# A change to a kernel

A Trainium2 kernel in Tile for eight cores. Each change is traced through the code before it is run; then its result is given, and at the end why.

## The inputs

From the reference program:

~~~python
D_MODEL = 1024
BATCH = 1
SEQ = 2048
DEPTH = 1
LRU_WIDTH = D_MODEL
LRU_BLOCKS = 16
LRU_BLOCK_W = LRU_WIDTH // LRU_BLOCKS
CONV_WIDTH = 4
LRU_C = 8.0
HEAD_DIM = 64
N_Q_HEADS = 16
N_KV_HEADS = 2
GQA_GROUP = N_Q_HEADS // N_KV_HEADS
ATTN_WIDTH = N_Q_HEADS * HEAD_DIM
KV_WIDTH = N_KV_HEADS * HEAD_DIM
WINDOW = 128
BLOCK = 128
IN_WIDTH = 2 * LRU_WIDTH + ATTN_WIDTH + 2 * KV_WIDTH
MIX_WIDTH = LRU_WIDTH + ATTN_WIDTH
D_FF = 4 * D_MODEL
EPS = 1e-6
NEG_INF = -1e30
kernel_name = "hymba_rglru_swa_sink_hybrid"
_drawn_inputs = setup_float32
def setup_float32(seed: int = 0) -> dict:
    key = jax.random.key(0)
    ks = jax.random.split(key, 24)
    f32 = jnp.float32
    def nrm(k, shape, scale):
        return jax.random.normal(k, shape, f32) * scale
    def gain(k, n):
        return jnp.ones((DEPTH, n), f32) + 0.02 * jax.random.normal(k, (DEPTH, n), f32)
    x = jax.random.normal(ks[0], (BATCH, SEQ, D_MODEL), f32)
    base = jax.random.uniform(ks[9], (DEPTH, LRU_WIDTH), f32, minval=0.9, maxval=0.999)
    s = base ** (1.0 / LRU_C)
    lru_lambda = jnp.log(s) - jnp.log1p(-s)
    return {
        "x": x,
        "norm_mix_g": gain(ks[1], D_MODEL),
        "w_in": nrm(ks[2], (DEPTH, D_MODEL, IN_WIDTH), D_MODEL ** -0.5),
        "conv_w": nrm(ks[3], (DEPTH, CONV_WIDTH, LRU_WIDTH), CONV_WIDTH ** -0.5),
        "conv_b": nrm(ks[4], (DEPTH, LRU_WIDTH), 0.02),
        "w_gate_a": nrm(ks[5], (DEPTH, LRU_BLOCKS, LRU_BLOCK_W, LRU_BLOCK_W), LRU_BLOCK_W ** -0.5),
        "b_gate_a": nrm(ks[6], (DEPTH, LRU_WIDTH), 0.02),
        "w_gate_x": nrm(ks[7], (DEPTH, LRU_BLOCKS, LRU_BLOCK_W, LRU_BLOCK_W), LRU_BLOCK_W ** -0.5),
        "b_gate_x": nrm(ks[8], (DEPTH, LRU_WIDTH), 0.02),
        "lru_lambda": lru_lambda,
        "attn_sinks": nrm(ks[10], (DEPTH, N_Q_HEADS), 0.5),
        "lru_out_g": gain(ks[11], LRU_WIDTH),
        "attn_out_g": gain(ks[12], ATTN_WIDTH),
        "w_out": nrm(ks[13], (DEPTH, MIX_WIDTH, D_MODEL), MIX_WIDTH ** -0.5),
        "norm_mlp_g": gain(ks[14], D_MODEL),
        "w_mlp_up": nrm(ks[15], (DEPTH, D_MODEL, D_FF), D_MODEL ** -0.5),
        "w_mlp_down": nrm(ks[16], (DEPTH, D_FF, D_MODEL), D_FF ** -0.5),
        "norm_final_g": jnp.ones((D_MODEL,), f32) + 0.02 * jax.random.normal(ks[17], (D_MODEL,), f32),
    }
def setup_float32(seed=0):
    import zlib
    import numpy as np
    out = dict(_drawn_inputs(seed))
    spreads = {}
    factors = {'b_gate_a': 8.0,
     'b_gate_x': 8.0,
     'attn_sinks': 8.0,
     'lru_out_g': 5.394,
     'attn_out_g': 5.409,
     'norm_mlp_g': 3.805,
     'norm_final_g': 2.88}
    for name, (base, spread) in spreads.items():
        noise = np.random.default_rng([zlib.crc32(name.encode()), seed]).standard_normal(out[name].shape)
        drawn = base * np.exp(spread * noise) if base else spread * noise
        out[name] = __import__('jax').numpy.asarray(drawn.astype(out[name].dtype))
    for name, factor in factors.items():
        out[name] = (out[name] * factor).astype(out[name].dtype)
    return out
def setup_inputs():
    return {k: jnp.asarray(v).astype(jnp.bfloat16) for k, v in setup_float32(0).items()}
~~~

## The kernel

This version passes the check below. Lines that stand in the diff are not repeated here, as marked.

~~~python
from contextlib import ExitStack
import numpy as np
import concourse.bass as bass
import concourse.tile as tile
from concourse import mybir
from concourse.libnrt import (
    PhysicalAddress,
    get_dma_mask_from_physical,
    logical_to_physical_core_id,
)
BF = mybir.dt.bfloat16
F32 = mybir.dt.float32
I32 = mybir.dt.int32
ACT = mybir.ActivationFunctionType
ALU = mybir.AluOpType
AX = mybir.AxisListType
P = 128
NEG = -1e30
NC = 8
T = 256
CH = ("core_a", "core_b", "hbm")
def input_shard_spec():
    return {}
def _table():
    t = np.zeros((NC, P, 32), np.float32)
    for r in range(NC):
        t[r, :, 0] = 1.0 if r > 0 else 0.0
        for q in range(NC):
            t[r, :, 8 + q] = 1.0 if (0 < q < r) else 0.0
            t[r, :, 16 + q] = 1.0 if (q > 0 and q >= r) else 0.0
            t[r, :, 24 + q] = 1.0 if q < r else 0.0
    return t
def kernel(tc, ins, outs):
    nc = tc.nc
    out = outs[0]
    x = ins["x"]
    V, S, G, PE = nc.vector, nc.scalar, nc.gpsimd, nc.tensor
    groups = [list(range(8))]
    def after(dependent, dependency):
        tc.add_manual_dep(
            dependent.ins, dependency.ins.name,
            mybir.DependencyInfo(mybir.DependencyClass.NoSync, mybir.DependencyReason.DATA), reason="order",
        )
    pid = nc.partition_id(engines=[mybir.EngineType.SP])
    table = nc.inline_tensor(_table(), name="core_table")
    es_ = ExitStack()
    cp = es_.enter_context(tc.tile_pool(name="const", bufs=1))
    wp = es_.enter_context(tc.tile_pool(name="w", bufs=8))
    ps = es_.enter_context(tc.tile_pool(name="ps", bufs=2, space=bass.MemoryType.PSUM))
# ... lines 50 to 56 stand in the diff
    G.affine_select(out=ident[:], in_=onesf[:], pattern=[[1, P]], compare_op=ALU.is_equal, fill=0.0, base=0, channel_multiplier=-1)
    x_sb = cp.tile([P, 3, 1024], BF, name="x_sb")
    xo = x[0, bass.ds(pid * T, T), :].rearrange("(t p) d -> p t d", p=P)
    rowg = cp.tile([8, P], BF, name="rowg")
    nc.scalar.dma_start(out=rowg[:], in_=ins["norm_mix_g"][0, :].rearrange("(j p) -> j p", p=P))
    rows = cp.tile([64, P], BF, name="rows")
    nc.scalar.dma_start(out=rows[32:64, :], in_=ins["conv_w"][0].rearrange("k (j p) -> (k j) p", p=P))
    sk = cp.tile([P, 16], BF, name="sk")
    for i, n in enumerate(["lru_lambda", "conv_b", "b_gate_a", "b_gate_x"]):
        (nc.scalar if i < 2 else nc.gpsimd).dma_start(out=rows[i * 8 : i * 8 + 8, :], in_=ins[n][0, :].rearrange("(j p) -> j p", p=P))
    nc.gpsimd.dma_start(out=sk[:], in_=ins["attn_sinks"][0:1, :].to_broadcast([P, 16]))
    for t in range(2):
        nc.sync.dma_start(out=x_sb[:, 1 + t, :], in_=xo[:, t, :])
    hrow = (pid * T + (NC * T - P)) % (NC * T)
    nc.sync.dma_start(out=x_sb[:, 0, :], in_=x[0, bass.ds(hrow, P), :])
    pt = cp.tile([P, 32], F32, name="pt")
    nc.sync.dma_start(out=pt[:], in_=table[bass.ds(pid, 1), :, :].rearrange("o p c -> p (o c)"))
    w_in, w_out, w_up, w_dn = ins["w_in"][0], ins["w_out"][0], ins["w_mlp_up"][0], ins["w_mlp_down"][0]
    w_in_r = w_in.rearrange("(k p) e -> p k e", p=P)
    def wchunk():
        return wp.tile([P, 4096], BF, name="wc")
    def load_cols(src_r, c0):
        w = wchunk()
        wv = w[:].rearrange("p (k e) -> p k e", k=8)
        nc.sync.dma_start(out=wv, in_=src_r[:, :, c0 : c0 + 512])
        return wv
    def load_rows(src, r0):
        w = wchunk()
        wv = w[:].rearrange("p (k e) -> p k e", k=4)
# ... lines 86 to 93 stand in the diff
            nc.sync.dma_start(out=gw[two * 64 : two * 64 + 64, gi, :, two * 64 : two * 64 + 64], in_=src[two])
    wkv = cp.tile([P, 8, 256], BF, name="wkv")
    wg = [load_cols(w_in_r, 1024 + i * 512) for i in range(2)]
    nc.sync.dma_start(out=wkv[:], in_=w_in_r[:, :, 3072:3328])
    wq = [load_cols(w_in_r, 2048 + i * 512) for i in range(2)]
    rows2 = cp.tile([24, P], BF, name="rows2")
    for i, n in enumerate(["lru_out_g", "attn_out_g", "norm_mlp_g"]):
# ... lines 101 to 140 stand in the diff
    up = bp.tile([P, 32, T], BF, name="up")
    upf = up[:].rearrange("p m t -> p (m t)")
    dg = upf[:, 0:4096].rearrange("p (k j c) -> p k j c", k=4, j=8)
    xl = upf[:, 4096:6168].rearrange("p (j t) -> p j t", j=8)
# ... lines 145 to 435 stand in the diff
    wd = [load_rows(w_dn, i * 4) for i in range(8)]
    orow = out[0].rearrange("(r t p) d -> t p r d", r=8, t=2)
    is0 = pid == 0
    with tc.collective(replica_groups=groups, shared_outs=[g[:] for g in gath], sems=2) as col:
        for t in range(2):
            xg = op_.tile([P, 2, 512], F32, name=f"xg{t}")
            for dh in range(2):
                ds = slice(dh * 512, dh * 512 + 512)
                pw = ps.tile([P, 512], F32, name="pj", tag="pj", bufs=3)
                for k in range(32):
                    PE.matmul(pw[:], up[:, k, t * P : (t + 1) * P], wd[k // 4][:, k % 4, ds], start=(k == 0), stop=(k == 31))
                V.tensor_tensor(out=x1[:, t, ds], in0=pw[:], in1=x1[:, t, ds], op=ALU.add)
                jk2 = op_.tile([P, 512], BF, name=f"jk2{t}{dh}")
                S.activation(out=jk2[:], in_=x1[:, t, ds], func=ACT.Square, accum_out=stats[:, 12 + t * 2 + dh : 13 + t * 2 + dh])
                if dh == 0:
                    G.tensor_tensor(out=xg[:, 0, :], in0=x1[:, t, ds], in1=gfin[:, ds], op=ALU.mult)
            c = 12 + t * 2
            V.tensor_tensor(out=stats[:, c : c + 1], in0=stats[:, c : c + 1], in1=stats[:, c + 1 : c + 2], op=ALU.add)
            rstd_of(stats[:, c : c + 1], stats[:, 16 + t : 17 + t])
            S.activation(out=ob[t][:, 0:512], in_=xg[:, 0, :], func=ACT.Copy, scale=stats[:, 16 + t : 17 + t])
            V.scalar_tensor_tensor(out=ob[t][:, 512:1024], in0=x1[:, t, 512:1024], scalar=stats[:, 16 + t : 17 + t], in1=gfin[:, 512:1024], op0=ALU.mult, op1=ALU.mult)
            for arm in tc.SwitchCoreId([mybir.EngineType.Pool], n=256):
                rank = arm.logical % 8
                if rank == 0:
                    if t == 0:
                        col.wait_entry_barrier(synchronizes=[])
                    total = 0
                    for r in range(1, 8):
                        src = logical_to_physical_core_id(arm.logical + r, arm.node_id_4)
                        total += bin(get_dma_mask_from_physical(src, int(arm) % 128)).count("1")
                    col.wait_inc(col.sems[t], total, acquire=[gath[t][:]])
                    continue
                dst = logical_to_physical_core_id(arm.logical - rank, arm.node_id_4)
                pa = PhysicalAddress.from_phys(dst, node_id=arm.node_id_4)
                col.remote_dma(
                    gath[t][:, rank, :], ob[t][:], remote_sem=col.sems[t], pid=pa.pnc, routing_id=pa.rid,
                    dma_engine_mask=get_dma_mask_from_physical(int(arm) % 128, dst),
                )
            nc.sync.dma_start(out=orow[t][:, 0, :], in_=ob[t][:], cond=is0)
            nc.sync.dma_start(out=orow[t][:, 1:8, :], in_=gath[t][:, 1:8, :], cond=is0)
    es_.close()
~~~

## The check

Each version is built for the chip and then run in the instruction-level simulator with its race detector on. The run must end, and the outputs must be finite and agree with the reference within bounds. A version can fail by a data race, a semaphore race, a deadlock, NaN or inf, wrong values, a read of memory that it has not written, or a refusal by the build. The simulator fills memory that was never written with NaN and refuses most reads of bytes that still belong to an earlier tile. Tile gives a tile its slot at its first write; tiles of one tag take their slots in the order in which the code first writes them, while other ready work may be reordered; a deadlock over slots is found when the kernel is built. The race detector takes semaphore waits and drains, with what follows from them, as order. Queue order serves between TensorE's matmuls and transposes, except in the row-tile case below; on another engine it does not order a compute instruction's write after an earlier compute instruction's read, whatever the distance. It also counts as data races, when nothing orders them, two engines on one PSUM bank and 32-partition quadrant, reads included; two matmuls from different row tiles of one tiling mode into one bank and quadrant; and two Pool instructions in which different Q7 cores both read or both write the same 16 partitions, the cores being counted from each operand's start partition. A wait on an engine's compute instruction covers its earlier compute instructions. Most reads of SBUF or PSUM bytes last written under another tensor's name are refused, padding included.

## Change 1, to the kernel above

~~~diff
--- before.py
+++ after.py
@@ -50,7 +50,9 @@
     wz = cp.tile([P, 512], BF, name="wz")
     V.memset(wz[:], 0.0)
     onesf = cp.tile([P, P], F32, name="onesf")
-    V.memset(onesf[:], 1.0)
+    G.memset(onesf[:], 1.0)
+    gw = cp.tile([P, 2, 8, P], BF, name="gw")
+    V.memset(gw[:], 0.0)
     mhalf = cp.tile([P, 2], F32, name="mhalf")
     V.memset(mhalf[:], -0.5)
     ident = cp.tile([P, P], BF, name="ident")
@@ -86,8 +88,6 @@
         nc.sync.dma_start(out=wv, in_=src[r0 * P : (r0 + 4) * P, :].rearrange("(k p) e -> p k e", p=P))
         return wv
     wx = [load_cols(w_in_r, i * 512) for i in range(2)]
-    gw = cp.tile([P, 2, 8, P], BF, name="gw")
-    G.memset(gw[:], 0.0)
     for gi, n in enumerate(["w_gate_a", "w_gate_x"]):
         src = ins[n][0].rearrange("(j two) c d -> two c j d", two=2)
         for two in range(2):
@@ -101,40 +101,24 @@
         nc.sync.dma_start(out=rows2[i * 8 : i * 8 + 8, :], in_=ins[n][0, :].rearrange("(j p) -> j p", p=P))
     gfin = cp.tile([P, 1024], BF, name="gfin")
     nc.sync.dma_start(out=gfin[:], in_=ins["norm_final_g"].rearrange("(o d) -> o d", o=1).to_broadcast([P, 1024]))
-    warm = ps.tile([P, 512], F32, name="pj", tag="pj", bufs=3)
-    for i in range(11):
-        PE.matmul(warm[:], wz[:, 0:128], wz[:], start=True, stop=True)
-    zb = cp.tile([P, P], F32, name="zb")
-    V.memset(zb[:], 0.0)
-    c1 = cp.tile([P, P], BF, name="c1")
-    G.affine_select(out=c1[:], in_=zb[:], pattern=[[-1, P]], compare_op=ALU.is_ge, fill=NEG, base=0, channel_multiplier=1)
-    mpf = cp.tile([P, P], F32, name="mpf")
-    G.affine_select(out=mpf[:], in_=onesf[:], pattern=[[1, P]], compare_op=ALU.is_gt, fill=0.0, base=0, channel_multiplier=-1)
-    mp = cp.tile([P, 2, P], I32, name="mp")
-    V.tensor_copy(out=mp[:, 1, :], in_=mpf[:])
-    V.tensor_scalar(out=mp[:, 0, :], in0=mpf[:], scalar1=pt[:, 0:1], scalar2=None, op0=ALU.mult)
+    x1 = cp.tile([P, 2, 1024], F32, name="x1")
+    stats = cp.tile([P, 24], F32, name="stats")
+    gmx = cp.tile([P, 8], F32, name="gmx")
+    pv = cp.tile([P, 64], F32, name="pv")
+    lam, cb, ba, bx = [pv[:, i * 8 : i * 8 + 8] for i in range(4)]
+    cw = pv[:, 32:64]
+    pv2 = cp.tile([P, 24], F32, name="pv2")
+    g_lru, g_att, g_mlp = [pv2[:, i * 8 : i * 8 + 8] for i in range(3)]
+    half = cp.tile([P, 2, 8], F32, name="half")
+    cc = cp.tile([P, 8], F32, name="cc")
+    sp = cp.tile([P, 8], F32, name="sp")
     tiny = cp.tile([P, 1], F32, name="tiny")
     V.memset(tiny[:], 1e-30)
     onesb = cp.tile([P, 1], BF, name="onesb")
     V.memset(onesb[:], 1.0)
-    nsk = cp.tile([P, 16], F32, name="nsk")
-    V.tensor_scalar(out=nsk[:], in0=sk[:], scalar1=-1.0, scalar2=None, op0=ALU.mult)
-    dup = cp.tile([P, 2, 2, 64], BF, name="dup")
-    for g in range(2):
-        for r in range(2):
-            V.tensor_copy(out=dup[:, g, r, :], in_=ident[:, g * 64 : g * 64 + 64])
-    identf = cp.tile([P, P], F32, name="identf")
-    V.tensor_copy(out=identf[:], in_=ident[:])
-    gmx = cp.tile([P, 8], F32, name="gmx")
-    psr = ps.tile([P, 8], BF, name="tp", tag="tp")
-    PE.transpose(psr[:], rowg[:], ident[0:8, 0:8])
-    V.tensor_copy(out=gmx[:], in_=psr[:])
-    x1 = cp.tile([P, 2, 1024], F32, name="x1")
-    stats = cp.tile([P, 24], F32, name="stats")
-    junk = cp.tile([P, 1024], BF, name="junk")
-    def rstd_of(ssq, dst, n=1024, eps=1e-6, w=1):
-        V.tensor_scalar(out=dst, in0=ssq, scalar1=1.0 / n, scalar2=eps, op0=ALU.mult, op1=ALU.add)
-        return G.tensor_tensor(out=dst, in0=dst, in1=mhalf[:, 0:w], op=ALU.pow)
+    def rstd_of(ssq, dst, n=1024, eps=1e-6):
+        G.tensor_scalar(out=dst, in0=ssq, scalar1=1.0 / n, scalar2=eps, op0=ALU.mult, op1=ALU.add)
+        return G.tensor_tensor(out=dst, in0=dst, in1=mhalf[:, 0:1], op=ALU.pow)
     bp = es_.enter_context(tc.tile_pool(name="mlp", bufs=1))
     bp2 = es_.enter_context(tc.tile_pool(name="mlp2", bufs=2))
     hmT = bp.tile([P, 8, T], BF, name="hmT")
@@ -145,291 +129,417 @@
     kd = upf[:, 6168:6936].rearrange("p (g t) -> p g t", g=2)
     kT = upf[:, 6936:7320]
     vs = upf[:, 7320:7710].rearrange("p (b s d) -> p b s d", b=3, s=2)
+    V.memset(vs[:, :, :, 64:65], 1.0)
     es2 = ExitStack()
     ap_ = es2.enter_context(tc.tile_pool(name="acts", bufs=1))
     tp2 = es2.enter_context(tc.tile_pool(name="tmp", bufs=2))
     tp3 = es2.enter_context(tc.tile_pool(name="tmp3", bufs=3))
-    hnT = ap_.tile([P, 8, 384], BF, name="hnT")
-    for t in (1, 2, 0):
+    act = lambda name, shape, dt=BF: ap_.tile(shape, dt, name=name)
+    t2k = lambda name, shape=(P, 1024): tp2.tile(list(shape), BF, name=name, tag="t2k", bufs=4)
+    pj_ = lambda shape, dt=F32: ps.tile(shape, dt, name="pj", tag="pj", bufs=3)
+    tp_ = lambda shape, dt=F32: ps.tile(shape, dt, name="tp", tag="tp", bufs=2)
+    big_ = lambda shape: ps.tile(shape, F32, name="big", tag="big", bufs=3)
+    hnT = act("hnT", [P, 8, 384])
+    xc = act("xc", [P, 8, T])
+    gel = act("gel", [P, 8, T])
+    a_ = act("a_", [P, 8, T], F32)
+    v_ = act("v_", [P, 8, T])
+    bt = act("bt", [P, 8, T])
+    gx = act("gx", [P, 8, T])
+    sta = act("sta", [P, 8], F32)
+    s1 = act("s1", [P, 8], F32)
+    st = cp.tile([P, 2, 8], F32, name="st")
+    qT = act("qT", [P, 8, T])
+    ya = act("ya", [P, 2, 1024])
+    yaT = act("yaT", [P, 8, T])
+    glx = act("glx", [P, 8, P])
+    hlast = act("hlast", [P, 8], F32)
+    order = tc.manual_schedule(engines={mybir.EngineType.PE})
+    order.__enter__()
+    warm = pj_([P, 512])
+    def warmup(n, w=512):
+        for i in range(n):
+            PE.matmul(warm[:, 0:w], wz[:, 0:128], wz[:, 0:w], start=True, stop=True)
+    warmup(11)
+    psr = tp_([P, 8], BF)
+    PE.transpose(psr[:], rowg[:], ident[0:8, 0:8])
+    V.tensor_copy(out=gmx[:], in_=psr[:])
+    warmup(3)
+    def norm_in(t):
         ssq = tp3.tile([P, 2], F32, name="ssq")
+        jk = t2k("jk")
         if t == 2:
-            V.scalar_tensor_tensor(out=junk[:], in0=x_sb[:, t, :], scalar=1.0, in1=x_sb[:, t, :], op0=ALU.mult, op1=ALU.mult, accum_out=ssq[:, 0:1])
+            V.scalar_tensor_tensor(out=jk[:], in0=x_sb[:, t, :], scalar=1.0, in1=x_sb[:, t, :], op0=ALU.mult, op1=ALU.mult, accum_out=ssq[:, 0:1])
         else:
-            jk = tp2.tile([P, 1024], BF, name="jk", tag="t2k", bufs=4)
             S.activation(out=jk[:], in_=x_sb[:, t, :], func=ACT.Square, accum_out=ssq[:, 0:1])
         rstd_of(ssq[:, 0:1], ssq[:, 1:2])
         if t == 0:
-            V.tensor_mul(out=ssq[:, 1:2], in0=ssq[:, 1:2], in1=pt[:, 0:1])
+            G.tensor_mul(out=ssq[:, 1:2], in0=ssq[:, 1:2], in1=pt[:, 0:1])
         dr = tp2.tile([P, P], BF, name="dr")
         V.tensor_scalar(out=dr[:], in0=ident[:], scalar1=ssq[:, 1:2], scalar2=None, op0=ALU.mult)
         for kh in range(2):
-            pst = ps.tile([P, 4, P], F32, name="pj", tag="pj", bufs=3)
+            pst = pj_([P, 4, P])
             for k in range(4):
-                lastx = PE.matmul(pst[:, k, :], x_sb[:, t, (kh * 4 + k) * P : (kh * 4 + k + 1) * P], dr[:], start=True, stop=True)
-            V.tensor_tensor(
-                out=hnT[:, kh * 4 : kh * 4 + 4, t * P : (t + 1) * P], in0=pst[:],
-                in1=gmx[:, kh * 4 : kh * 4 + 4].unsqueeze(2).to_broadcast([P, 4, P]), op=ALU.mult,
-            )
-    pv = cp.tile([P, 64], F32, name="pv")
-    ps_rows = ps.tile([P, 64], BF, name="tp", tag="tp")
-    after(PE.transpose(ps_rows[:], rows[:], ident[0:64, 0:64]), lastx)
+                PE.matmul(pst[:, k, :], x_sb[:, t, (kh * 4 + k) * P : (kh * 4 + k + 1) * P], dr[:], start=True, stop=True)
+            if t != 1 and kh == 1:
+                for k in range(4):
+                    S.activation(out=hnT[:, 4 + k, t * P : (t + 1) * P], in_=pst[:, k, :], func=ACT.Copy, scale=gmx[:, 4 + k : 5 + k])
+            else:
+                V.tensor_tensor(
+                    out=hnT[:, kh * 4 : kh * 4 + 4, t * P : (t + 1) * P], in0=pst[:],
+                    in1=gmx[:, kh * 4 : kh * 4 + 4].unsqueeze(2).to_broadcast([P, 4, P]), op=ALU.mult,
+                )
+    norm_in(1)
+    ps_rows = tp_([P, 64], BF)
+    PE.transpose(ps_rows[:], rows[:], ident[0:64, 0:64])
     V.tensor_copy(out=pv[:], in_=ps_rows[:])
-    lam, cb, ba, bx = [pv[:, i * 8 : i * 8 + 8] for i in range(4)]
-    cw = pv[:, 32:64]
-    pv2 = cp.tile([P, 24], F32, name="pv2")
-    g_lru, g_att, g_mlp = [pv2[:, i * 8 : i * 8 + 8] for i in range(3)]
-    half = cp.tile([P, 2, 8], F32, name="half")
+    norm_in(2)
+    norm_in(0)
     V.tensor_scalar(out=half[:].rearrange("p a j -> p (a j)"), in0=pv[:, 16:32], scalar1=0.5, scalar2=None, op0=ALU.mult)
-    cc = cp.tile([P, 8], F32, name="cc")
-    sp = cp.tile([P, 8], F32, name="sp")
     softp = S.activation(out=sp[:], in_=lam, func=ACT.Softplus, scale=-1.0)
     V.tensor_scalar(out=cc[:], in0=sp[:], scalar1=-4.0, scalar2=None, op0=ALU.mult)
     for kk in range(4):
-        (V if kk < 2 else G).tensor_tensor(
+        (V if kk == 3 else G).tensor_tensor(
             out=dg[:, kk], in0=ident[:].unsqueeze(1).to_broadcast([P, 8, P]),
             in1=cw[:, kk * 8 : kk * 8 + 8].unsqueeze(2).to_broadcast([P, 8, P]), op=ALU.mult,
         )
-    xc = ap_.tile([P, 8, T], BF, name="xc")
-    gel = ap_.tile([P, 8, T], BF, name="gel")
-    V.memset(vs[:, :, :, 64:65], 1.0)
-    a_ = ap_.tile([P, 8, T], F32, name="a_")
-    v_ = ap_.tile([P, 8, T], BF, name="v_")
-    bt = ap_.tile([P, 8, T], BF, name="bt")
-    gx = ap_.tile([P, 8, T], BF, name="gx")
-    sta = ap_.tile([P, 8], F32, name="sta")
+    def xproj(m):
+        pj = pj_([P, 259])
+        for k in range(8):
+            PE.matmul(pj[:], wx[m // 4][:, k, (m % 4) * P : (m % 4 + 1) * P], hnT[:, k, 125:384], start=(k == 0), stop=(k == 7))
+        S.copy(out=xl[:, m, :], in_=pj[:])
+    def conv(m):
+        pcv = tp_([P, T])
+        for kk in range(4):
+            PE.matmul(pcv[:], dg[:, kk, m, :], xl[:, m, kk : kk + 256], start=(kk == 0), stop=(kk == 3))
+        V.tensor_scalar(out=xc[:, m, :], in0=pcv[:], scalar1=cb[:, m : m + 1], scalar2=None, op0=ALU.add)
+    gt = {}
     gate_acts = []
-    for j2 in range(4):
-        jr = slice(j2 * 2, j2 * 2 + 2)
-        for m in (j2 * 2, j2 * 2 + 1):
-            pj = ps.tile([P, 259], F32, name="pj", tag="pj", bufs=3)
-            for k in range(8):
-                PE.matmul(pj[:], wx[m // 4][:, k, (m % 4) * P : (m % 4 + 1) * P], hnT[:, k, 125:384], start=(k == 0), stop=(k == 7))
-            S.copy(out=xl[:, m, :], in_=pj[:])
-            pcv = ps.tile([P, T], F32, name="tp", tag="tp")
-            for kk in range(4):
-                PE.matmul(pcv[:], dg[:, kk, m, :], xl[:, m, kk : kk + 256], start=(kk == 0), stop=(kk == 3))
-            V.tensor_scalar(out=xc[:, m, :], in0=pcv[:], scalar1=cb[:, m : m + 1], scalar2=None, op0=ALU.add)
-        ta = tp2.tile([P, 2, T], F32, name="ta")
-        tx = tp2.tile([P, 2, T], BF, name="tx")
-        th = tp2.tile([P, 2, T], F32, name="th")
-        for jj in range(2):
-            j = j2 * 2 + jj
-            pg = ps.tile([P, 2, T], F32, name="big", tag="big", bufs=3)
-            for gi in range(2):
-                PE.matmul(pg[:, gi, :], gw[:, gi, j, :], xc[:, j, :], start=True, stop=True)
-            gate_acts.append(S.activation(out=ta[:, jj, :], in_=pg[:, 0, :], func=ACT.Tanh, scale=0.5, bias=half[:, 0, j : j + 1], accum_out=sta[:, j : j + 1]))
-            S.activation(out=tx[:, jj, :], in_=pg[:, 1, :], func=ACT.Tanh, scale=0.5, bias=half[:, 1, j : j + 1])
-            G.tensor_scalar(out=ta[:, jj, :], in0=ta[:, jj, :], scalar1=1.0, scalar2=cc[:, j : j + 1], op0=ALU.add, op1=ALU.mult)
+    def gates(j):
+        jj = j % 2
+        if jj == 0:
+            gt[0] = (tp2.tile([P, 2, T], F32, name="ta"), tp2.tile([P, 2, T], BF, name="tx"), tp2.tile([P, 2, T], F32, name="th"))
+        ta, tx, th = gt[0]
+        pg = big_([P, 2, T])
+        for gi in range(2):
+            PE.matmul(pg[:, gi, :], gw[:, gi, j, :], xc[:, j, :], start=True, stop=True)
+        gate_acts.append(S.activation(out=ta[:, jj, :], in_=pg[:, 0, :], func=ACT.Tanh, scale=0.5, bias=half[:, 0, j : j + 1], accum_out=sta[:, j : j + 1]))
+        after(gate_acts[-1], softp)
+        after(S.activation(out=tx[:, jj, :], in_=pg[:, 1, :], func=ACT.Tanh, scale=0.5, bias=half[:, 1, j : j + 1]), softp)
+        G.tensor_scalar(out=ta[:, jj, :], in0=ta[:, jj, :], scalar1=1.0, scalar2=cc[:, j : j + 1], op0=ALU.add, op1=ALU.mult)
+        if jj == 0:
+            return
+        jr = slice(j - 1, j + 1)
         S.activation(out=a_[:, jr, :], in_=ta[:], func=ACT.Exp)
         gate_acts.append(S.activation(out=th[:], in_=ta[:], func=ACT.Tanh, scale=-1.0))
-        u = ta
-        G.tensor_tensor(out=u[:], in0=a_[:, jr, :], in1=a_[:, jr, :], op=ALU.mult)
-        V.scalar_tensor_tensor(out=v_[:, jr, :], in0=u[:], scalar=1.0, in1=th[:], op0=ALU.add, op1=ALU.mult)
+        G.tensor_tensor(out=ta[:], in0=a_[:, jr, :], in1=a_[:, jr, :], op=ALU.mult)
+        V.scalar_tensor_tensor(out=v_[:, jr, :], in0=ta[:], scalar=1.0, in1=th[:], op0=ALU.add, op1=ALU.mult)
         V.scalar_tensor_tensor(out=gx[:, jr, :], in0=tx[:], scalar=1.0, in1=xc[:, jr, :], op0=ALU.add, op1=ALU.mult)
-    s1 = ap_.tile([P, 8], F32, name="s1")
-    st = cp.tile([P, 2, 8], F32, name="st")
+    gelus = []
+    def gproj(m2):
+        pj = pj_([P, 2, T])
+        for mm in range(2):
+            m = m2 * 2 + mm
+            for k in range(8):
+                PE.matmul(pj[:, mm, :], wg[m // 4][:, k, (m % 4) * P : (m % 4 + 1) * P], hnT[:, k, 128:384], start=(k == 0), stop=(k == 7))
+        gelus.append(S.activation(out=gel[:, m2 * 2 : m2 * 2 + 2, :], in_=pj[:], func=ACT.Gelu_apprx_tanh))
+        return gelus[-1]
+    def kvproj():
+        pk = big_([P, 384])
+        for k in range(8):
+            PE.matmul(pk[:], wkv[:, k, 0:128], hnT[:, k, :], start=(k == 0), stop=(k == 7))
+        S.copy(out=kT, in_=pk[:])
+        pvv = big_([P, 3, P])
+        for b in range(3):
+            for k in range(8):
+                PE.matmul(pvv[:, b, :], hnT[:, k, b * P : (b + 1) * P], wkv[:, k, 128:256], start=(k == 0), stop=(k == 7))
+        S.copy(out=vs[:, :, :, 0:64], in_=pvv[:].rearrange("p b (s d) -> p b s d", s=2))
+    def kdup():
+        for g in range(2):
+            pk2 = big_([P, 384])
+            PE.matmul(pk2[:], dup[:, g, :, :].rearrange("p a b -> p (a b)"), kT, start=True, stop=True)
+            V.tensor_copy(out=kd[:, g, :], in_=pk2[:])
+    def qproj(m2):
+        pj = pj_([P, 2, T])
+        for mm in range(2):
+            m = m2 * 2 + mm
+            for k in range(8):
+                PE.matmul(pj[:, mm, :], wq[m // 4][:, k, (m % 4) * P : (m % 4 + 1) * P], hnT[:, k, 128:384], start=(k == 0), stop=(k == 7))
+        S.activation(out=qT[:, m2 * 2 : m2 * 2 + 2, :], in_=pj[:], func=ACT.Copy, scale=0.125)
+    for m in range(10):
+        if m < 8:
+            xproj(m)
+        if 1 <= m < 9:
+            conv(m - 1)
+        if m >= 2:
+            gates(m - 2)
+        if m == 4:
+            zb = cp.tile([P, P], F32, name="zb")
+            G.memset(zb[:], 0.0)
+            c1 = cp.tile([P, P], BF, name="c1")
+            G.affine_select(out=c1[:], in_=zb[:], pattern=[[-1, P]], compare_op=ALU.is_ge, fill=NEG, base=0, channel_multiplier=1)
+            mpf = cp.tile([P, P], F32, name="mpf")
+            G.affine_select(out=mpf[:], in_=onesf[:], pattern=[[1, P]], compare_op=ALU.is_gt, fill=0.0, base=0, channel_multiplier=-1)
+            mp = cp.tile([P, 2, P], I32, name="mp")
+            V.tensor_copy(out=mp[:, 1, :], in_=mpf[:])
+            V.tensor_scalar(out=mp[:, 0, :], in0=mpf[:], scalar1=pt[:, 0:1], scalar2=None, op0=ALU.mult)
+            nsk = cp.tile([P, 16], F32, name="nsk")
+            V.tensor_scalar(out=nsk[:], in0=sk[:], scalar1=-1.0, scalar2=None, op0=ALU.mult)
+            dup = cp.tile([P, 2, 2, 64], BF, name="dup")
+            for g in range(2):
+                G.tensor_copy(out=dup[:, g], in_=ident[:, g * 64 : g * 64 + 64].unsqueeze(1).to_broadcast([P, 2, 64]))
+            identf = cp.tile([P, P], F32, name="identf")
+            G.tensor_copy(out=identf[:], in_=ident[:])
+        if m == 8:
+            gproj(0)
+        if m == 9:
+            gproj(1)
     V.scalar_tensor_tensor(out=s1[:], in0=sta[:], scalar=float(T), in1=cc[:], op0=ALU.add, op1=ALU.mult)
-    after(gate_acts[0], softp)
     aend = S.activation(out=st[:, 0, :], in_=s1[:], func=ACT.Exp)
-    sq = v_
     sqs = []
     for hh in range(2):
         hs = slice(hh * 4, hh * 4 + 4)
-        q_ = S.activation(out=sq[:, hs, :], in_=v_[:, hs, :], func=ACT.Sqrt, scale=0.25, bias=tiny[:])
+        q_ = S.activation(out=v_[:, hs, :], in_=v_[:, hs, :], func=ACT.Sqrt, scale=0.25, bias=tiny[:])
         after(q_, aend)
         sqs.append(q_)
-        V.tensor_mul(out=bt[:, hs, :], in0=sq[:, hs, :], in1=gx[:, hs, :])
+        V.tensor_mul(out=bt[:, hs, :], in0=v_[:, hs, :], in1=gx[:, hs, :])
         for j in range(hh * 4, hh * 4 + 4):
             hl = tp2.tile([P, T], F32, name="hl")
             V.tensor_tensor_scan(out=hl[:], data0=a_[:, j, :], data1=bt[:, j, :], initial=0.0, op0=ALU.mult, op1=ALU.add)
             G.tensor_copy(out=st[:, 1, j : j + 1], in_=hl[:, T - 1 : T])
-    pst = ps.tile([16, P], F32, name="tp", tag="tp")
-    PE.transpose(pst[:], st[:].rearrange("p a j -> p (a j)"), identf[:])
-    st16 = cp.tile([16, P], F32, name="st16")
-    V.tensor_copy(out=st16[:], in_=pst[:])
-    every = cp.tile([16, 8, P], F32, name="every")
-    with tc.collective(replica_groups=groups, shared_outs=[every[:]], sems=1) as col:
-        inc = col.remote_dma_broadcast_einops(every[:], st16[:], remote_sem=col.sems[0], repeat="R p f -> S p R f")
-        col.wait_inc(col.sems[0], inc, acquire=[every[:]])
-    for m2 in range(4):
-        pj = ps.tile([P, 2, T], F32, name="pj", tag="pj", bufs=3)
-        for mm in range(2):
-            m = m2 * 2 + mm
-            for k in range(8):
-                PE.matmul(pj[:, mm, :], wg[m // 4][:, k, (m % 4) * P : (m % 4 + 1) * P], hnT[:, k, 128:384], start=(k == 0), stop=(k == 7))
-        ge = S.activation(out=gel[:, m2 * 2 : m2 * 2 + 2, :], in_=pj[:], func=ACT.Gelu_apprx_tanh)
-        after(ge, sqs[-1])
-    qT = ap_.tile([P, 8, T], BF, name="qT")
-    V.memset(vs[:, :, :, 64:65], 1.0)
-    def qproj(m2):
-        pj = ps.tile([P, 2, T], F32, name="pj", tag="pj", bufs=3)
-        for mm in range(2):
-            m = m2 * 2 + mm
-            for k in range(8):
-                PE.matmul(pj[:, mm, :], wq[m // 4][:, k, (m % 4) * P : (m % 4 + 1) * P], hnT[:, k, 128:384], start=(k == 0), stop=(k == 7))
-        V.tensor_scalar(out=qT[:, m2 * 2 : m2 * 2 + 2, :], in0=pj[:], scalar1=0.125, scalar2=None, op0=ALU.mult)
-    pk = ps.tile([P, 384], F32, name="pj", tag="pj", bufs=3)
-    for k in range(8):
-        PE.matmul(pk[:], wkv[:, k, 0:128], hnT[:, k, :], start=(k == 0), stop=(k == 7))
-    S.copy(out=kT, in_=pk[:])
-    pvv = ps.tile([P, 3, P], F32, name="pj", tag="pj", bufs=3)
-    for b in range(3):
-        for k in range(8):
-            PE.matmul(pvv[:, b, :], hnT[:, k, b * P : (b + 1) * P], wkv[:, k, 128:256], start=(k == 0), stop=(k == 7))
-    S.copy(out=vs[:, :, :, 0:64], in_=pvv[:].rearrange("p b (s d) -> p b s d", s=2))
-    for g in range(2):
-        pk2 = ps.tile([P, 384], F32, name="pj", tag="pj", bufs=3)
-        PE.matmul(pk2[:], dup[:, g, :, :].rearrange("p a b -> p (a b)"), kT, start=True, stop=True)
-        S.copy(out=kd[:, g, :], in_=pk2[:])
-    for m2 in range(4):
-        qproj(m2)
-    ps_rows2 = ps.tile([P, 24], BF, name="tp", tag="tp")
+    gproj(2)
+    kvproj()
+    kdup()
+    gproj(3)
+    for g_ in gelus:
+        for q_ in sqs:
+            after(g_, q_)
+    ps_rows2 = tp_([P, 24], BF)
     PE.transpose(ps_rows2[:], rows2[:], ident[0:24, 0:24])
     V.tensor_copy(out=pv2[:], in_=ps_rows2[:])
-    glx = ap_.tile([P, 8, P], BF, name="glx")
     G.tensor_copy(out=glx[:], in_=g_lru.unsqueeze(2).to_broadcast([P, 8, P]))
-    ya = ap_.tile([P, 2, 1024], BF, name="ya")
-    yaT = ap_.tile([P, 8, T], BF, name="yaT")
+    wo_l = [load_rows(w_out, i * 4) for i in range(2)]
+    wo_a = [load_rows(w_out, 8 + i * 4) for i in range(2)]
+    every = cp.tile([16, 8, P], F32, name="every")
+    def carry_out():
+        pst = tp_([16, P])
+        PE.transpose(pst[:], st[:].rearrange("p a j -> p (a j)"), identf[:])
+        st16 = cp.tile([16, P], F32, name="st16")
+        V.tensor_copy(out=st16[:], in_=pst[:])
+        with tc.collective(replica_groups=groups, shared_outs=[every[:]], sems=1) as col:
+            inc = col.remote_dma_broadcast_einops(every[:], st16[:], remote_sem=col.sems[0], repeat="R p f -> S p R f")
+            col.wait_inc(col.sems[0], inc, acquire=[every[:]])
+    cA = cp.tile([P, 8, 8], F32, name="cA")
+    cH = cp.tile([P, 8, 8], F32, name="cH")
+    cO = cp.tile([P, 8, 8], F32, name="cO")
+    def carry_in():
+        pev = tp_([P, 8, 2, 8])
+        for r in range(8):
+            PE.transpose(pev[:, r, :, :].rearrange("p a j -> p (a j)"), every[:, r, :], identf[0:16, 0:16])
+        ev = pev[:].rearrange("p r a j -> p a j r")
+        bc = lambda c0: pt[:, c0 : c0 + 8].unsqueeze(1).to_broadcast([P, 8, 8])
+        V.tensor_tensor(out=cA[:], in0=ev[:, 0], in1=bc(8), op=ALU.mult)
+        V.tensor_tensor(out=cA[:], in0=cA[:], in1=bc(16), op=ALU.add)
+        V.tensor_tensor(out=cH[:], in0=ev[:, 1], in1=bc(24), op=ALU.mult)
+        fl = lambda a: a[:].rearrange("p j r -> p (j r)")
+        V.tensor_tensor_scan(out=fl(cO), data0=fl(cA), data1=fl(cH), initial=0.0, op0=ALU.mult, op1=ALU.add)
     nskv = nsk[:].rearrange("p (c j s) -> p c s j", s=2, c=4)
-    exps = {0: [], 1: []}
-    def attention(b):
-        for c in range(4):
-            mx = tp3.tile([P, 3, 2, 2], F32, name="mx")
-            pr = tp3.tile([P, 4, P], BF, name="pr")
-            for s in range(2):
-                nm, es = mx[:, 0, s, :], mx[:, 1, s, :]
-                Sg = ps.tile([P, 2, 2, P], F32, name="big", tag="big", bufs=3)
-                for jj in range(2):
-                    PE.matmul(
-                        Sg[:, jj, :, :].rearrange("p w k -> p (w k)"),
-                        qT[s * 64 : (s + 1) * 64, c * 2 + jj, b * P : (b + 1) * P],
-                        kd[s * 64 : (s + 1) * 64, c // 2, b * P : b * P + 256],
-                        start=(jj == 0), stop=False, skip_group_check=True,
-                    )
+    at = {}
+    def scores(n):
+        b, c = n // 4, n % 4
+        mx = tp3.tile([P, 3, 2, 2], F32, name="mx")
+        pr = tp3.tile([P, 4, P], BF, name="pr")
+        at[n] = [mx, pr]
+        for s in range(2):
+            nm = mx[:, 0, s, :]
+            Sg = big_([P, 2, 2, P])
+            for jj in range(2):
                 PE.matmul(
-                    Sg[:, :, 1, :], ident[:], c1[:].unsqueeze(1).to_broadcast([P, 2, P]),
-                    start=False, stop=True, skip_group_check=True,
+                    Sg[:, jj, :, :].rearrange("p w k -> p (w k)"),
+                    qT[s * 64 : (s + 1) * 64, c * 2 + jj, b * P : (b + 1) * P],
+                    kd[s * 64 : (s + 1) * 64, c // 2, b * P : b * P + 256],
+                    start=(jj == 0), stop=False, skip_group_check=True,
                 )
-                V.copy_predicated(Sg[:, :, 1, :], mp[:, b, :].unsqueeze(1).to_broadcast([P, 2, P]), Sg[:, :, 0, :])
-                V.tensor_reduce(out=nm, in_=Sg[:, :, 1, :], axis=AX.X, op=ALU.max, negate=True)
-                V.tensor_tensor(out=nm, in0=nm, in1=nskv[:, c, s], op=ALU.min)
-                for jj in range(2):
-                    exps[b].append(S.activation(out=pr[:, s * 2 + jj, :], in_=Sg[:, jj, 1, :], func=ACT.Exp, bias=nm[:, jj : jj + 1]))
-            nm, es, rd = [mx[:, i, :, :].rearrange("p s j -> p (s j)") for i in range(3)]
-            V.tensor_tensor(out=mx[:, 1, :, :], in0=mx[:, 0, :, :], in1=nskv[:, c], op=ALU.subtract)
-            exps[b].append(S.activation(out=es, in_=es, func=ACT.Exp))
-            ptp = ps.tile([P, 4, P], BF, name="tp", tag="tp")
-            for i in range(4):
-                PE.transpose(ptp[:, i, :], pr[:, i, :], ident[:])
-            pT = tp3.tile([P, 4, P], BF, name="pT")
-            S.copy(out=pT[:], in_=ptp[:])
-            pc = tp3.tile([P, 4, P], BF, name="pc")
-            pp = tp3.tile([P, 4, P], BF, name="pp")
-            G.affine_select(out=pp[:], in_=pT[:], pattern=[[0, 4], [-1, P]], compare_op=ALU.is_gt, fill=0.0, base=0, channel_multiplier=1)
-            G.affine_select(out=pc[:], in_=pT[:], pattern=[[0, 4], [1, P]], compare_op=ALU.is_ge, fill=0.0, base=0, channel_multiplier=-1)
-            po = ps.tile([P, 4, 65], F32, name="tp", tag="tp")
-            for i in range(4):
-                PE.matmul(po[:, i, :], pp[:, i, :], vs[:, b, c // 2, :], start=True, stop=False)
-                PE.matmul(po[:, i, :], pc[:, i, :], vs[:, b + 1, c // 2, :], start=False, stop=True)
-            V.tensor_tensor(out=rd, in0=po[:, :, 64], in1=es, op=ALU.add)
-            V.reciprocal(out=rd, in_=rd)
-            yv = ya[:, b, :].rearrange("p (c j s d) -> p c s j d", s=2, c=4, j=2)
-            V.tensor_tensor(
-                out=yv[:, c], in0=po[:, :, 0:64].rearrange("p (s j) d -> p s j d", s=2),
-                in1=mx[:, 2, :, :].unsqueeze(3).to_broadcast([P, 2, 2, 64]), op=ALU.mult,
+            PE.matmul(
+                Sg[:, :, 1, :], ident[:], c1[:].unsqueeze(1).to_broadcast([P, 2, P]),
+                start=False, stop=True, skip_group_check=True,
             )
-        jk = tp2.tile([P, 1024], BF, name="jk", tag="t2k", bufs=4)
+            V.copy_predicated(Sg[:, :, 1, :], mp[:, b, :].unsqueeze(1).to_broadcast([P, 2, P]), Sg[:, :, 0, :])
+            V.tensor_reduce(out=nm, in_=Sg[:, :, 1, :], axis=AX.X, op=ALU.max, negate=True)
+            V.tensor_tensor(out=nm, in0=nm, in1=nskv[:, c, s], op=ALU.min)
+            for jj in range(2):
+                after(S.activation(out=pr[:, s * 2 + jj, :], in_=Sg[:, jj, 1, :], func=ACT.Exp, bias=nm[:, jj : jj + 1]), gelus[-1])
+        V.tensor_tensor(out=mx[:, 1, :, :], in0=mx[:, 0, :, :], in1=nskv[:, c], op=ALU.subtract)
+        es = mx[:, 1, :, :].rearrange("p s j -> p (s j)")
+        after(S.activation(out=es, in_=es, func=ACT.Exp), gelus[-1])
+    def probs(n):
+        mx, pr = at[n]
+        ptp = tp_([P, 4, P], BF)
+        for i in range(4):
+            PE.transpose(ptp[:, i, :], pr[:, i, :], ident[:])
+        pT = tp3.tile([P, 4, P], BF, name="pT")
+        S.copy(out=pT[:], in_=ptp[:])
+        pc = tp3.tile([P, 4, P], BF, name="pc")
+        pp = tp3.tile([P, 4, P], BF, name="pp")
+        G.affine_select(out=pp[:], in_=pT[:], pattern=[[0, 4], [-1, P]], compare_op=ALU.is_gt, fill=0.0, base=0, channel_multiplier=1)
+        G.affine_select(out=pc[:], in_=pT[:], pattern=[[0, 4], [1, P]], compare_op=ALU.is_ge, fill=0.0, base=0, channel_multiplier=-1)
+        at[n] += [pc, pp]
+    def pvmul(n):
+        b, c = n // 4, n % 4
+        mx, pr, pc, pp = at[n]
+        es, rd = [mx[:, i, :, :].rearrange("p s j -> p (s j)") for i in (1, 2)]
+        po = tp_([P, 4, 65])
+        for i in range(4):
+            PE.matmul(po[:, i, :], pp[:, i, :], vs[:, b, c // 2, :], start=True, stop=False)
+            PE.matmul(po[:, i, :], pc[:, i, :], vs[:, b + 1, c // 2, :], start=False, stop=True)
+        V.tensor_tensor(out=rd, in0=po[:, :, 64], in1=es, op=ALU.add)
+        V.reciprocal(out=rd, in_=rd)
+        yv = ya[:, b, :].rearrange("p (c j s d) -> p c s j d", s=2, c=4, j=2)
+        V.tensor_tensor(
+            out=yv[:, c], in0=po[:, :, 0:64].rearrange("p (s j) d -> p s j d", s=2),
+            in1=mx[:, 2, :, :].unsqueeze(3).to_broadcast([P, 2, 2, 64]), op=ALU.mult,
+        )
+    def attn_t(b):
+        jk = t2k("jk")
         S.activation(out=jk[:], in_=ya[:, b, :], func=ACT.Square, accum_out=stats[:, b : b + 1])
-        pst = ps.tile([P, 8, P], BF, name="tp", tag="tp")
+        pst = tp_([P, 8, P], BF)
         for k in range(8):
             PE.transpose(pst[:, k, :], ya[:, b, k * P : (k + 1) * P], ident[:])
         V.tensor_tensor(
             out=yaT[:, :, b * P : (b + 1) * P], in0=pst[:], in1=g_att.unsqueeze(2).to_broadcast([P, 8, P]), op=ALU.mult
         )
         rstd_of(stats[:, b : b + 1], stats[:, 2 + b : 3 + b])
-    attention(0)
-    after(exps[0][0], ge)
-    wo_l = [load_rows(w_out, i * 4) for i in range(2)]
-    wo_a = [load_rows(w_out, 8 + i * 4) for i in range(2)]
-    def wout(t, yT, w, rcol, base):
-        for dh in range(2):
-            ds = slice(dh * 512, dh * 512 + 512)
-            pw = ps.tile([P, 512], F32, name="pj", tag="pj", bufs=3)
-            for k in range(8):
-                PE.matmul(pw[:], yT(k, t), w[k // 4][:, k % 4, ds], start=(k == 0), stop=(k == 7))
-            V.scalar_tensor_tensor(out=x1[:, t, ds], in0=pw[:], scalar=stats[:, rcol + t : rcol + t + 1], in1=base(t)[:, ds], op0=ALU.mult, op1=ALU.add)
-    pev = ps.tile([P, 8, 2, 8], F32, name="tp", tag="tp")
-    for r in range(8):
-        PE.transpose(pev[:, r, :, :].rearrange("p a j -> p (a j)"), every[:, r, :], identf[0:16, 0:16])
-    ev = pev[:].rearrange("p r a j -> p a j r")
-    cA = cp.tile([P, 8, 8], F32, name="cA")
-    cH = cp.tile([P, 8, 8], F32, name="cH")
-    cO = cp.tile([P, 8, 8], F32, name="cO")
-    bc = lambda c0: pt[:, c0 : c0 + 8].unsqueeze(1).to_broadcast([P, 8, 8])
-    V.tensor_tensor(out=cA[:], in0=ev[:, 0], in1=bc(8), op=ALU.mult)
-    V.tensor_tensor(out=cA[:], in0=cA[:], in1=bc(16), op=ALU.add)
-    V.tensor_tensor(out=cH[:], in0=ev[:, 1], in1=bc(24), op=ALU.mult)
-    fl = lambda a: a[:].rearrange("p j r -> p (j r)")
-    V.tensor_tensor_scan(out=fl(cO), data0=fl(cA), data1=fl(cH), initial=0.0, op0=ALU.mult, op1=ALU.add)
     yg = [hnT[:, :, t * P : (t + 1) * P] for t in range(2)]
     hh_ = [gx[:, :, t * P : (t + 1) * P] for t in range(2)]
-    hlast = ap_.tile([P, 8], F32, name="hlast")
-    for t in range(2):
+    ylru = {}
+    def scan2(t):
         tsl = slice(t * P, (t + 1) * P)
         for j in range(8):
             init = cO[:, j, 7:8] if t == 0 else hlast[:, j : j + 1]
             V.tensor_tensor_scan(out=hh_[t][:, j, :], data0=a_[:, j, tsl], data1=bt[:, j, tsl], initial=init, op0=ALU.mult, op1=ALU.add)
         if t == 0:
             V.tensor_copy(out=hlast[:], in_=hh_[0][:, :, P - 1])
-        y = tp2.tile([P, 8, P], BF, name="y", tag="t2k", bufs=4)
-        ysq = tp2.tile([P, 8, P], BF, name="ysq", tag="t2k", bufs=4)
+        y = t2k("y", (P, 8, P))
+        ysq = t2k("ysq", (P, 8, P))
+        ylru[t] = ysq
         V.tensor_mul(out=y[:], in0=hh_[t], in1=gel[:, :, tsl])
+        V.tensor_mul(out=yg[t], in0=y[:], in1=glx[:])
         S.activation(out=ysq[:], in_=y[:], func=ACT.Square)
-        V.tensor_mul(out=yg[t], in0=y[:], in1=glx[:])
-        psl = ps.tile([P, 1], F32, name="tp", tag="tp")
+    def ssq_lru(t):
+        psl = tp_([P, 1])
         for j in range(8):
-            PE.matmul(psl[:], ysq[:, j, :], onesb[:], start=(j == 0), stop=(j == 7))
+            PE.matmul(psl[:], ylru[t][:, j, :], onesb[:], start=(j == 0), stop=(j == 7))
         V.tensor_copy(out=stats[:, 4 + t : 5 + t], in_=psl[:])
         rstd_of(stats[:, 4 + t : 5 + t], stats[:, 6 + t : 7 + t])
-        wout(t, lambda k, t: yg[t][:, k, :], wo_l, 6, lambda t: x_sb[:, 1 + t, :])
-    def attn_out(t):
-        tsl = slice(t * P, (t + 1) * P)
-        wout(t, lambda k, t: yaT[:, k, t * P : (t + 1) * P], wo_a, 2, lambda t: x1[:, t, :])
-        x1b = tp2.tile([P, 1024], BF, name="x1b", tag="t2k", bufs=4)
-        G.tensor_copy(out=x1b[:], in_=x1[:, t, :])
-        jk = tp2.tile([P, 1024], BF, name="jk", tag="t2k", bufs=4)
-        S.activation(out=jk[:], in_=x1[:, t, :], func=ACT.Square, accum_out=stats[:, 8 + t : 9 + t])
-        rstd_of(stats[:, 8 + t : 9 + t], stats[:, 10 + t : 11 + t])
+    def wout(t, dh, lru, mid=None):
+        ds = slice(dh * 512, dh * 512 + 512)
+        first = lru
+        pw = pj_([P, 512])
+        for k in range(8):
+            if lru:
+                PE.matmul(pw[:], yg[t][:, k, :], wo_l[k // 4][:, k % 4, ds], start=(k == 0), stop=(k == 7))
+            else:
+                PE.matmul(pw[:], yaT[:, k, t * P : (t + 1) * P], wo_a[k // 4][:, k % 4, ds], start=(k == 0), stop=(k == 7))
+        if mid:
+            mid()
+        rc = (6 if lru else 2) + t
+        base = x_sb[:, 1 + t, ds] if first else x1[:, t, ds]
+        V.scalar_tensor_tensor(out=x1[:, t, ds], in0=pw[:], scalar=stats[:, rc : rc + 1], in1=base, op0=ALU.mult, op1=ALU.add)
+    mn = {}
+    def norm_mlp(t):
+        x1b = t2k("x1b")
+        jk = t2k("jk")
+        for dh in range(2):
+            ds = slice(dh * 512, dh * 512 + 512)
+            S.activation(out=jk[:, ds], in_=x1[:, t, ds], func=ACT.Square, accum_out=stats[:, 8 + t * 2 + dh : 9 + t * 2 + dh])
+            G.tensor_copy(out=x1b[:, ds], in_=x1[:, t, ds])
+        c = 8 + 2 * t
+        G.tensor_tensor(out=stats[:, c : c + 1], in0=stats[:, c : c + 1], in1=stats[:, c + 1 : c + 2], op=ALU.add)
+        rstd_of(stats[:, c : c + 1], stats[:, c + 1 : c + 2])
         dr = tp2.tile([P, P], BF, name="dr")
-        V.tensor_scalar(out=dr[:], in0=ident[:], scalar1=stats[:, 10 + t : 11 + t], scalar2=None, op0=ALU.mult)
+        V.tensor_scalar(out=dr[:], in0=ident[:], scalar1=stats[:, c + 1 : c + 2], scalar2=None, op0=ALU.mult)
+        mn[t] = (x1b, dr)
+    def mlp_t(t):
+        x1b, dr = mn[t]
         for kh in range(2):
-            pst = ps.tile([P, 4, P], F32, name="pj", tag="pj", bufs=3)
+            pst = pj_([P, 4, P])
             for k in range(4):
                 PE.matmul(pst[:, k, :], x1b[:, (kh * 4 + k) * P : (kh * 4 + k + 1) * P], dr[:], start=True, stop=True)
             V.tensor_tensor(
-                out=hmT[:, kh * 4 : kh * 4 + 4, tsl], in0=pst[:],
+                out=hmT[:, kh * 4 : kh * 4 + 4, t * P : (t + 1) * P], in0=pst[:],
                 in1=g_mlp[:, kh * 4 : kh * 4 + 4].unsqueeze(2).to_broadcast([P, 4, P]), op=ALU.mult,
             )
-    attn_out(0)
-    attention(1)
-    attn_out(1)
-    es2.close()
     w_up_r = w_up.rearrange("(k p) e -> p k e", p=P)
-    wu = [load_cols(w_up_r, i * 512) for i in range(4)]
+    wu = []
     def upmm(ms, tsl, n):
-        pj = ps.tile([P, len(ms), n], F32, name="pj", tag="pj", bufs=3)
+        pj = pj_([P, len(ms), n])
         for i, m in enumerate(ms):
             for k in range(8):
                 PE.matmul(pj[:, i, :], wu[m // 4][:, k, (m % 4) * P : (m % 4 + 1) * P], hmT[:, k, tsl], start=(k == 0), stop=(k == 7))
         rl = bp2.tile([P, len(ms), n], BF, name="rl")
         S.activation(out=rl[:], in_=pj[:], func=ACT.Relu)
         V.tensor_mul(out=up[:, ms[0] : ms[-1] + 1, tsl], in0=rl[:], in1=rl[:])
-    for t in range(2):
-        for m4 in range(4):
-            upmm([m4 * 4 + i for i in range(4)], slice(t * P, (t + 1) * P), P)
+    def up4(t, m4):
+        upmm([m4 * 4 + i for i in range(4)], slice(t * P, (t + 1) * P), P)
+    qproj(0)
+    carry_out()
+    scores(0)
+    qproj(1)
+    scores(1)
+    probs(0)
+    qproj(2)
+    wu += [load_cols(w_up_r, i * 512) for i in range(2)]
+    scores(2)
+    probs(1)
+    pvmul(0)
+    qproj(3)
+    wu += [load_cols(w_up_r, i * 512) for i in range(2, 4)]
+    carry_in()
+    scan2(0)
+    scores(3)
+    probs(2)
+    pvmul(1)
+    scores(4)
+    probs(3)
+    pvmul(2)
+    wout(0, 0, True, lambda: ssq_lru(0))
+    scan2(1)
+    scores(5)
+    probs(4)
+    pvmul(3)
+    wout(0, 1, True)
+    scores(6)
+    attn_t(0)
+    probs(5)
+    pvmul(4)
+    scores(7)
+    wout(0, 0, False)
+    probs(6)
+    pvmul(5)
+    wout(0, 1, False)
+    norm_mlp(0)
+    probs(7)
+    pvmul(6)
+    wout(1, 0, True, lambda: ssq_lru(1))
+    pvmul(7)
+    wout(1, 1, True)
+    mlp_t(0)
+    attn_t(1)
+    up4(0, 0)
+    up4(0, 1)
+    wout(1, 0, False)
+    wout(1, 1, False)
+    norm_mlp(1)
+    up4(0, 2)
+    up4(0, 3)
+    mlp_t(1)
+    es2.close()
+    for m4 in range(4):
+        up4(1, m4)
     wu += [load_cols(w_up_r, i * 512) for i in range(4, 8)]
     for m2 in range(8, 16):
         upmm([m2 * 2, m2 * 2 + 1], slice(0, T), T)
+    order.__exit__(None, None, None)
     op_ = es_.enter_context(tc.tile_pool(name="outp", bufs=1, reuse_waits="tile"))
     gath = [op_.tile([P, 8, 1024], BF, name=f"gath{t}") for t in range(2)]
     ob = [op_.tile([P, 1024], BF, name=f"ob{t}") for t in range(2)]
~~~

### Trace

1. Hunks in order.
 (a) `onesf` memset moves from V to G; `gw` and its memset move earlier, from G to V.
 (b) The old `gw` lines go.
 (c) Setup is regrouped: `junk` is dropped, and `x1`, `stats`, `pv`, `pv2`, `half`, `cc`, `sp` move up. `rstd_of` runs wholly on G and loses `w`.
 (d) The `vs` ones-column memset moves to the front. PE is put under `tc.manual_schedule`. The body becomes functions called in a hand-made order. Tags are `pj` 3, `tp` 2, `big` 3, `t2k` 4, the `tp3` tiles 3, `wc` 8. The carry collective is split into `carry_out` and `carry_in`. Stats columns 8 to 11 get a new layout. New `after` edges join gates, gelus, sqrts and exps.

2. Hunk (a). `gw` is zeroed by V before the sync DMAs fill its diagonal blocks, and the tile carries that WAW. `onesf` is written by G and read by G's `affine_select`; both operands start at partition 0, so core k touches the same 16 partitions in each. Closed.

3. Hunk (c): is `rstd_of` legal on G? Its operands are `ssq`, `stats` and `mhalf`, all SBUF. For `ssq`, S or V writes column 0, G writes column 1, and `pow` runs in place. The remaining calls in the last section pass no `w`. `G.tensor_mul` on `ssq` with `pt[:, 0:1]` is SBUF only. No G operand in the new code is in PSUM: `glx` reads `pv2`, `x1b` reads `x1`, `dup` and `identf` read `ident`, `pp`/`pc` read `pT`. This respects the Trainium skill's PSUM page, which bars GpSimd there.

4. PSUM capacity: 3 + 2 + 3 = 8 banks, one per tile. Largest tiles are `[P,2,T]` F32 = 2048 bytes and `[P,8,P]` BF = 2048 bytes. Fits.

5. Does fixed PE order make a slot cycle in `pj`? `warm` takes one slot and is never read; its last writer is `warmup(3)`, so it frees before it is needed again. `norm_in` frees each `pst` by V or by four S copies. `xproj(m)` frees by `S.copy`. Then `gproj(0)` (m=8), `gproj(1)` (m=9) and `gproj(2)` fill three slots, and none may free until their gelus run. Each gelu has `after(g_, q_)` on both sqrts. The sqrts wait on `aend`, which waits on `s1`, hence on all of `sta`, hence on `gates(7)`.

6. `gates(7)` runs at m=9 before `gproj(1)`, in `big` not `pj`. `conv(7)` at m=8 is in `tp` and `xproj(7)` came at m=7. So no sqrt needs a PE instruction behind `gproj(1)`. `gproj(3)`, the fourth `pj` user, waits on `gelu(0)`, which waits on sqrts that can run. `kvproj` and `kdup` between use `big`, freed by `S.copy` and `V.tensor_copy`. No cycle.

7. Two gelus (0 and 1) are created in code before the sqrts they depend on. Does that close a loop? The sqrts touch `v_` and `tiny`; the gelus touch `pj` and `gel`. No path leads from gelu to sqrt. Both are on S, so a NoSync edge is an order on one queue. How the builder takes an edge to a later-traced instruction is not printed; the graph itself is acyclic.

8. Attention tiles. `mx`/`pr`: `scores` 0, 1, 2 fill three slots; `pvmul(0)` comes before `scores(3)`. Middle: `scores(5)` follows `pvmul(2)`, leaving 3, 4, 5. Last: `scores(7)` follows `pvmul(4)`, leaving 5, 6, 7. `pc`/`pp`: at `probs(2)` entries 1 and 2 are live after `pvmul(0)`; at `probs(7)`, entries 6 and 7 after `pvmul(5)`. Three suffice. `big`: two per `scores`, freed by exps that wait only on `gelus[-1]`, whose matmuls precede `qproj(0)`.

9. `t2k`, four slots. First writes run jk, jk, jk, y0, ysq0, y1, ysq1, jk, then (`norm_mlp(0)`) jk, x1b, then jk, jk, x1b. `ysq0` is read by `ssq_lru(0)` before `scan2(1)`. At `norm_mlp(0)` only `ysq1` still awaits a later PE read, so jk and x1b fit. `x1b0` is read in `mlp_t(0)`. Closed. `dr` with two slots: `norm_mlp(0)` and `norm_mlp(1)` each find one free.

10. `wc`, eight slots: `wx`, `wg`, `wq`, `wo_l` make 8. `wo_a` takes `wx`'s (last read `xproj(7)`), `wu[0:2]` take `wg`'s (last read `gproj(3)`), `wu[2:4]` take `wq`'s (last read `qproj(3)`, traced before). `wu[4:8]` take `wo_l` and `wo_a`, last read in `wout(1,1,False)`. `up4` uses `m // 4` at most 3, so only `wu[0:4]`. No PE read sits ahead of what its load waits for.

11. In `wout(0, 0, True, mid)`, `pw` is held until V has `stats[:, 6]`, which needs `ssq_lru(0)`'s matmuls into a `tp` tile. These stand next in PE order and need no `pj`. Closed. V's read of `stats` is traced after `mid()`, so it sees the fresh value.

12. Aliases in `up`. `dg` 0:4096, `xl` to 6168 (8×259), `kd` to 6936, `kT` to 7320, `vs` to 7710 (390). `up4` writes m = 0..15, flat 0:4096, only `dg`, whose last read was `conv(7)`. m ≥ 16 is written after `pvmul(7)`. The early memset of column 64 is not overwritten, as `kvproj` writes 0:64 only.

13. `yg[0]` is `hnT[:, :, 0:128]`, `yg[1]` 128:256. `kvproj` and `qproj(3)` are traced before `scan2(0)`, so the tracked WAR covers both. `hh_` lies in `gx`, read earlier by the `bt` product.

14. Values. `stats` 0,1→2,3 attention; 4,5→6,7 LRU; `c = 8 + 2t` sums halves into c, then rstd overwrites c+1 after its use; the last section uses 12 to 17. `wout` writes `x1` from `x_sb` with `True` first for each (t, dh), then adds with `False`. `attn_t(0)` follows `pvmul(3)`, `attn_t(1)` follows `pvmul(7)`. `cO` from `carry_in` precedes `scan2(0)`. `identf`, `c1`, `mp`, `nsk`, `dup` are written at m=4, before their readers.

15. PSUM races. For `Sg`, V's predicated copy and reduce precede S's exp through `nm`. Within one `scores` call each half s has its own bank, so there the 64-row tiles s=0 and s=1 do not share one; a later call takes a bank only once its exps have freed it. `norm_in`'s `pst` is read by one engine only. Groups within a bank run one after another, so a later `start` spoils no open sum.

16. Cross-core: `st16` is sent into `every` in `carry_out`, and `every` is consumed in `carry_in`; each core sends before it waits. The internals of `collective` are not printed, but its calls are unaltered and no core's send needs another's data. The final gather is unchanged.

17. Weighing: no fault was found. The riskiest access is `gproj(3)` taking a `pj` slot held for gelus tied to later-traced sqrts; it closes because `gates(7)` precedes `gproj(1)` in PE order. The remaining doubt is the builder's handling of that edge. The forecast is a pass.

Verdict before the run: it passes the check (chance of passing: 80 in 100).

### Result

The version passed the check.

## Why change 1 passed

A near version read memory that it had not written, or went out of bounds:

~~~text
concourse.bass_interp.WorkerFailure: Worker process crashed during simulation: 1 (exit code 1), 2 (exit code 1), 3 (exit code 1), 4 (exit code 1), 5 (exit code 1), 6 (exit code 1), 7 (exit code 1), 8 (exit code 1)
Worker 1 raised RuntimeError: Attempt to read data for sbuf tensor stats_157 (id: 26) accessed memory that's uninitialized
(The other workers' errors are in this exception's `raised`, and on stderr.)
~~~

From that version to this one:

~~~diff
--- before.py
+++ after.py
@@ -432,5 +432,5 @@
         V.tensor_copy(out=stats[:, 4 + t : 5 + t], in_=psl[:])
         rstd_of(stats[:, 4 + t : 5 + t], stats[:, 6 + t : 7 + t])
-    def wout(t, dh, lru):
+    def wout(t, dh, lru, mid=None):
         ds = slice(dh * 512, dh * 512 + 512)
         first = lru
@@ -441,4 +441,6 @@
             else:
                 PE.matmul(pw[:], yaT[:, k, t * P : (t + 1) * P], wo_a[k // 4][:, k % 4, ds], start=(k == 0), stop=(k == 7))
+        if mid:
+            mid()
         rc = (6 if lru else 2) + t
         base = x_sb[:, 1 + t, ds] if first else x1[:, t, ds]
@@ -501,6 +503,5 @@
     probs(3)
     pvmul(2)
-    wout(0, 0, True)
-    ssq_lru(0)
+    wout(0, 0, True, lambda: ssq_lru(0))
     scan2(1)
     scores(5)
@@ -520,6 +521,5 @@
     probs(7)
     pvmul(6)
-    wout(1, 0, True)
-    ssq_lru(1)
+    wout(1, 0, True, lambda: ssq_lru(1))
     pvmul(7)
     wout(1, 1, True)
~~~

The easiest place to break is the first output-projection half for the LRU branch. `wout(0, 0, True, ...)` ends with V's `scalar_tensor_tensor` using `scalar=stats[:, rc : rc + 1]`, where `rc = 6 + t`. The only writer of columns 6 and 7 is `rstd_of(stats[:, 4 + t : 5 + t], stats[:, 6 + t : 7 + t])` inside `ssq_lru`.

Tile orders a read after writes traced before it. A writer traced later gives the read nothing to wait for.

The near version called `wout(0, 0, True)` and then `ssq_lru(0)`, and the same pair for t = 1. V therefore read the column before its first write was traced. The message, "sbuf tensor stats_157 ... uninitialized", names the tensor and not the column; column 6 is likely, since `wout(0, 0, True)` comes first.

In this version `if mid: mid()` stands after the eight `pw` matmuls and before `rc` and the V instruction. `lambda: ssq_lru(0)` and `lambda: ssq_lru(1)` thus put the writer before the reader, while PE still issues the projection first.

`wout(0, 1, True)` and `wout(1, 1, True)` come later still. The `False` calls read columns 2 and 3, written by `attn_t`, which precedes them. `psl` takes a `tp` slot, so holding `pw` blocks nothing. This reasoning comes from the code and the message.

On a chip. No chip run of this version is shown, and a pass in the simulator leaves that open.

The trace in hindsight. The forecast was right, and step 11 decided it: "V's read of `stats` is traced after `mid()`". Step 17 ranked `gproj(3)`'s `pj` slot as riskier, though the near version broke at step 11's place.

Step 8, "exps that wait only on `gelus[-1]`", is false: they also read `Sg` and `bias=nm`, so they wait for PE and V's copy, reduce and min. Step 10 has `wo_l` and `wo_a` both "last read in `wout(1,1,False)`"; that holds for `wo_a`, while `wo_l` is last read in `wout(1, 1, True)`. Both are harmless to the verdict.

Step 7 left open how the builder takes an edge to a later-traced instruction, and step 16 the internals of `collective`. The pass shows that neither fails this kernel in the build and the simulator; it does not show how either works.

To carry over. When a kernel's blocks are reordered by hand under Tile, check for each read of a shared statistics tile that the call writing that column is traced earlier, even where the intended engine order places the writer's matmuls later.
